# A change to a kernel

A Trainium2 kernel in raw Bass. Each change is traced through the code before it is run; then its result is given, and at the end why.

## The inputs

From the reference program:

~~~python
D_MODEL = 1024
BATCH = 1
SEQ = 1024
DEPTH = 2
DEC_BATCH = 8
DEC_SEQ = 4
PAST_LEN = 256
PAGE_SIZE = 128
N_A_LAYERS = DEPTH // 2
N_B_LAYERS = DEPTH - N_A_LAYERS
D_RNN = D_MODEL
N_LRU_BLOCKS = 8
LRU_BLOCK = D_RNN // N_LRU_BLOCKS
LRU_C = 8.0
CONV_A_WIDTH = 4
N_HEADS = 16
HEAD_DIM = D_MODEL // N_HEADS
D_FF = 3 * D_MODEL
CONV_F_WIDTH = 3
Q_BLOCK = 128
FORGET_BIAS_OFFSET = 3.0
RMS_EPS = 1e-6
kernel_name = "yoco_hawk_fox_convffn_step"
~~~

The reference program's inputs, by name, type and shape:

~~~text
x_prompt: float32 [1, 1024, 1024]
x_sample: float32 [8, 4, 1024]
cache_k: float32 [20, 128, 16, 64]
cache_v: float32 [20, 128, 16, 64]
cache_logf: float32 [20, 128, 16]
state_lru_h: float32 [1, 8, 1024]
state_lru_conv: float32 [1, 8, 3, 1024]
state_ffn_conv: float32 [2, 8, 2, 3072]
page_table: int32 [8, 2]
norm_a_g: float32 [1, 1024]
w_a_in: float32 [1, 1024, 2048]
conv_a_w: float32 [1, 4, 1024]
conv_a_b: float32 [1, 1024]
w_a_gate: float32 [1, 8, 128, 256]
b_a_gate: float32 [1, 8, 256]
lru_lambda: float32 [1, 1024]
w_a_out: float32 [1, 1024, 1024]
norm_f_g: float32 [2, 1024]
w_f_in: float32 [2, 1024, 6144]
conv_f_w: float32 [2, 3, 3072]
conv_f_b: float32 [2, 3072]
w_f_out: float32 [2, 3072, 1024]
norm_kv_g: float32 [1024]
w_kv: float32 [1024, 2064]
b_forget: float32 [16]
norm_b_g: float32 [1, 1024]
w_q: float32 [1, 1024, 1024]
w_o: float32 [1, 1024, 1024]
norm_out_g: float32 [1024]
~~~

## The kernel

This version passes the check below. Parts that the changes do not touch are left out, as marked.

~~~python
from contextlib import ExitStack
import numpy as np
import concourse.bass as bass
from concourse import mybir
F32 = mybir.dt.float32
F32R = mybir.dt.float32r
BF16 = mybir.dt.bfloat16
I32 = mybir.dt.int32
ALU = mybir.AluOpType
ACT = mybir.ActivationFunctionType
P = 128
D = 1024
KT = D // P
SEQ = 1024
DB, DS = 8, 4
NS = DB * DS
T = SEQ + NS
CH = T // 3
TAIL = SEQ - 2 * CH
NH, HD = 16, 64
NHP = NH // 2
PAST, PAGE = 256, 128
# ... lines 23 to 27 left out
NQB = SEQ // P
# ... lines 29 to 32 left out
DK = PAST + NS
YCHUNKS = [(0, 384), (384, 768), (768, 1056)]
B_CONSTS = 6 + DB * NPG
UNITS = 1 + 2 * NQB
# ... lines 37 to 40 left out
    return min(2 * n + 2, J_AOUT - 1)
J_FG = J_F0 + FSTEPS * FJ
J_QKV = J_FG + 1
J_O = J_QKV + 3 * NHP
J_F1 = J_O + KT
# ... lines 46 to 54 stand in the diff
    with ctx:
        base = (nc.sbuf_base + 31) // 32 * 32
        end = [base]
        def at(name, shape, dt, offset):
            return nc.alloc_sbuf_tensor_at(name, shape, dt, offset=offset)
# ... lines 60 to 64 left out
        def sem(name):
            return ctx.enter_context(nc.semaphore(name))
# ... lines 67 to 70 left out
        XH = at("XH", [P, KT, T], F32R, o_x)
        XL = at("XL", [P, KT, T], F32R, o_x + 4 * KT * T)
# ... lines 73 to 76 left out
        WR = at("WR", [P, 2, KT * P], F32, region(2 * KT * P))
        WH = at("WH", [P, 2, KT * P], F32R, region(2 * KT * P))
        WL = at("WL", [P, 2, KT * P], F32R, region(2 * KT * P))
        RS = at("RS", [P, T], F32, region(T))
# ... lines 81 to 84 left out
        ident = at("ident", [P, P], F32, region(P))
# ... lines 86 to 101 left out
        XCH = at("XCH", [P, T], F32R, o); o += 4 * T
        XCL = at("XCL", [P, T], F32R, o); o += 4 * T
        GWH = at("GWH", [P, KT, 2 * P], F32R, o); o += 8 * KT * P
        GWL = at("GWL", [P, KT, 2 * P], F32R, o); o += 8 * KT * P
        assert o <= end_x
        GWR = at("GWR", [P, KT, 2 * P], F32, o_xc)
        SQ = [GR[:, 0, :], GR[:, 1, :], GI[:, 0, :], GI[:, 1, :], TM[:, 0, :], TM[:, 1, :], U[:, 0, :], U[:, 1, :]]
# ... lines 109 to 129 left out
        QS = at("QS", [P, T], F32, o); o += 4 * T
        KS = at("KS", [P, T], F32, o); o += 4 * T
# ... lines 132 to 138 left out
        NF_last = at("NF_last", [P, SEQ], F32, o_y + 4 * T)
# ... lines 140 to 142 left out
        SB = at("SB", [P, 2, SEQ], F32, o); o += 8 * SEQ
# ... lines 144 to 147 left out
        VS = at("VS", [P, T], F32, o_p + 12 * SEQ)
        o += 12 * SEQ + 4 * T
        NF = at("NF", [P, SEQ], F32, o); o += 4 * SEQ
# ... lines 151 to 157 left out
        DM = at("DM", [2 * NS, DK], F32, o_c + 4 * 576)
# ... lines 159 to 161 left out
        C1 = at("C1", [P, DK], F32, o_p + 4 * DK)
        CN = at("CN", [NS, DK], F32, o_p + 8 * DK)
        LP = at("LP", [P, NPG, DB, NH], F32, o_p + 12 * DK)
        LNX = at("LNX", [NS, DB, NH], F32, o_p + 12 * DK + 4 * 256)
        ON16 = at("ON16", [NH, SEQ], F32, o_p + 12 * DK + 4 * 384)
        maskF = at("maskF", [P, P], F32, o_p + 8 * SEQ + 4 * 512)
        o_t = o_c + 4 * 864
        nmax = at("nmax", [P, UNITS], F32, o_t)
        lsum = at("lsum", [P, UNITS], F32, o_t + 4 * 32)
        linv = at("linv", [P, UNITS], F32, o_t + 4 * 64)
        bfg = at("bfg", [NH, 1], F32, o_t + 4 * 96)
        identB = at("identB", [P, P], BF16, o_t + 4 * 128)
        maskB = at("maskB", [P, P], BF16, o_t + 4 * 192)
        psum = ctx.enter_context(nc.psum_tensor("psum", [P, 8, 512], F32))
        def acc(slot):
# ... lines 177 to 183 stand in the diff
            return T_alt if c == NHP - 1 and v % 2 else T_ps
        def v_place(c):
            return T_alt if c == NHP - 1 else T_ps
        def pt_buf(bufs, c, d):
            return bufs[d % 2 if c == NHP - 1 else 0]
        def pt_unit(bufs, c, v):
            return pt_buf(bufs, c, (v - 1) // 2)[:, 0:UNIT_OF[v][1] + 1, v % 2, :]
        def t_blocks(c, v):
# ... lines 192 to 198 stand in the diff
        gain_ld, ones_ld, const_ld, gw_ld = sem("gain_ld"), sem("ones_ld"), sem("const_ld"), sem("gw_ld")
        x_ld = [sem(f"x_ld{n}") for n in range(KT)]
        raw_ld = [sem("raw_ld0"), sem("raw_ld1")]
        w_gained, w_hi, w_ready = sem("w_gained"), sem("w_hi"), sem("w_ready")
        job_done, acc_read = sem("job_done"), sem("acc_read")
        x_hi, x_lo, sq_done, sq_sum = sem("x_hi"), sem("x_lo"), sem("sq_done"), sem("sq_sum")
        ms_done, sqrt_done, rstd_ready = sem("ms_done"), sem("sqrt_done"), sem("rstd_ready")
        gw_hi, gw_lo, lam_step = sem("gw_hi"), sem("gw_lo"), sem("lam_step")
        a_pad, a_win, a_rows, a_conv = sem("a_pad"), sem("a_win"), sem("a_rows"), sem("a_conv")
        xc_done, xc_hi, xc_lo = sem("xc_done"), sem("xc_hi"), sem("xc_lo")
        gate_mm, gate_rd = sem("gate_mm"), sem("gate_rd")
        tanh_done, a0_done, m_done, mm2_done = sem("tanh_done"), sem("a0_done"), sem("m_done"), sem("mm2_done")
        a_done, root_done, ix_done, b_done = sem("a_done"), sem("root_done"), sem("ix_done"), sem("b_done")
        scan_done, hs_done, h_dec = sem("scan_done"), sem("hs_done"), sem("h_dec")
        sq_acc, root_ready, rc_ready, rs_t = sem("sq_acc"), sem("root_ready"), sem("rc_ready"), sem("rs_t")
        col_done = sem("col_done")
        rs_act, rs_dve, x_free = sem("rs_act"), sem("rs_dve"), sem("x_free")
        br_gelu, y_done, y_hi, y_lo = sem("br_gelu"), sem("y_done"), sem("y_hi"), sem("y_lo")
        a_out = sem("a_out")
        f_pad, f_par, f_win, f_rows = sem("f_pad"), sem("f_par"), sem("f_win"), sem("f_rows")
        f_c1, f_c2, f_c3, f_gelu = sem("f_c1"), sem("f_c2"), sem("f_c3"), sem("f_gelu")
        h_done, h_hi, h_lo, f_out = sem("h_done"), sem("h_hi"), sem("h_lo"), sem("f_out")
        b_const, fg_one, fg_step, fg_act = sem("b_const"), sem("fg_one"), sem("fg_step"), sem("fg_act")
        lf_ready, lf_out, nf_out = sem("lf_ready"), sem("lf_out"), sem("nf_out")
        lnt, lnx, df_mm, df_rd, qx_zero = sem("lnt"), sem("lnx"), sem("df_mm"), sem("df_rd"), sem("qx_zero")
        nf_ld, sel_ld, mask_ready = sem("nf_ld"), sem("sel_ld"), sem("mask_ready")
        logits_seen, probs_seen = sem("logits_seen"), sem("probs_seen")
        cc_ld = [sem(f"cc_ld{b}") for b in range(DB)]
        q_hi, q_lo, k_hi, k_lo, qd_done = sem("q_hi"), sem("q_lo"), sem("k_hi"), sem("k_lo"), sem("qd_done")
        v_t, v_hi, v_lo, vn_rd = sem("v_t"), sem("v_hi"), sem("v_lo"), sem("vn_rd")
# ... lines 229 to 234 stand in the diff
        y_mm, y_evicted, y_squared, y_summed = sem("y_mm"), sem("y_evicted"), sem("y_squared"), sem("y_summed")
        y_col, y_root, y_rcol, y_rs = sem("y_col"), sem("y_root"), sem("y_rcol"), sem("y_rs")
        def wait(eng, s, v):
            if not isinstance(v, int) or v > 0:
                eng.wait_ge(s, v)
# ... lines 240 to 252 left out
        def load_weights(sp, src, first, per=0, step=0):
            first, per, step = fixed(first, per, step)
            J, par, (n, _) = first + per * step, first % 2, shape_of(first)
            wait(sp, w_ready, J - 1)
            sp.dma_start(WR[:, par, 0:n], src).then_inc(raw_ld[par], 16)
        def hi_weights(act, first, per=0, step=0):
            first, per, step = fixed(first, per, step)
            if first >= J_END:
                return
            J, par, (n, gained) = first + per * step, first % 2, shape_of(first)
            if gained:
                act.wait_ge(w_gained, J - J_FG + 1)
            else:
                act.wait_ge(raw_ld[par], 16 * (first // 2 + 1 + per // 2 * step))
            wait(act, job_done, J - 1)
            nc.scalar.activation(WH[:, par, 0:n], WR[:, par, 0:n], ACT.Copy).then_inc(w_hi, 1)
        def lo_weights(dve, first, per=0, step=0):
            first, per, step = fixed(first, per, step)
            if first >= J_END:
                return
            J, par, (n, _) = first + per * step, first % 2, shape_of(first)
            dve.wait_ge(w_hi, J + 1)
            nc.vector.tensor_tensor(WL[:, par, 0:n], WR[:, par, 0:n], WH[:, par, 0:n].bitcast(F32),
                                    ALU.subtract).then_inc(w_ready, 1)
        def k_step(k, slot, wslot, xh, xl, nk, m=P):
            wh = WH[:, wslot, k * m:(k + 1) * m]
            wl = WL[:, wslot, k * m:(k + 1) * m]
            for w, x, part in ((wh, xh, 0), (wh, xl, 1), (wl, xh, 2)):
                for c in range(3):
                    mm = nc.tensor.matmul(psum[0:m, 3 * slot + c, 0:CH], w, x[:, k, c * CH:(c + 1) * CH],
                                          start=(k == 0 and part == 0), stop=(k == nk - 1 and part == 2),
                                          skip_group_check=True)
            return mm
        def job(pe, first, per, step, xh, xl, nk=KT, before_k=None, after_k=None, m=P, freed=None):
# ... lines 287 to 289 left out
            for k in range(nk):
                if before_k:
                    before_k(k)
                mm = k_step(k, par, par, xh, xl, nk, m)
# ... lines 294 to 335 left out
        def root(act, p):
            for c, (bank, a, b) in enumerate(PIECES):
                act.wait_ge(ms_done, 3 * (p - 1) + c + 1)
                nc.scalar.activation(RS[:, a:b], psum[:, bank, 0:b - a], ACT.Sqrt,
                                     bias=cvec[:, 0:1]).then_inc(sqrt_done, 1)
# ... lines 341 to 359 left out
        def scaled(dve, slot, out):
            return nc.vector.tensor_tensor(thirds(out), acc(slot), thirds(RS[:, :]), ALU.mult)
        block = ctx.enter_context(nc.Block())
        @block.sync
        def _(sp):
# ... lines 365 to 424 left out
            def load_cache(name, hp):
                for b in range(DB):
                    for g in range(NPG):
                        sp.dma_start(CC[:, b, g * PAGE:(g + 1) * PAGE],
                                     ins[name][page[NPG * b + g], hp]).then_inc(cc_ld[b], 16)
            load_cache("ck", 0)
            sp.dma_start(SEL[:, :], ins["sel"][0]).then_inc(sel_ld, 16)
            sp.wait_ge(lf_ready, 1)
            sp.dma_start(outs["logf"], VS[0:NH, :]).then_inc(lf_out, 16)
            sp.wait_ge(fg_step, 4)
            sp.dma_start(ins["nf"], KS[0:NH, 0:SEQ]).then_inc(nf_out, 16)
            sp.wait_ge(nf_out, 16)
            load_weights(sp, ins["wqkv"][1, 0], J_QKV + 3)
            sp.wait_ge(acc_read, J_QKV + 2)
            sp.dma_start(outs["k"][0], KS[:, :]).then_inc(k_out, 16)
            def keys_twice(c, t, h):
                kll = KLL1_last if c == NHP - 1 and h == 1 else KLL[h]
# ... lines 442 to 446 left out
                             ).then_inc(kl_dup, 16)
            def pair(c, t):
                hp, u0, last = c + 2 * t, UNITS * c + 2 * UNITS * t, c == NHP - 1
                if c == 0:
                    keys_twice(0, 0, 0)
# ... lines 452 to 458 stand in the diff
                load_cache("cv", hp)
                if not last:
                    sp.dma_start(SEL[:, :], ins["sel"][hp + 1]).then_inc(sel_ld, 16)
                    load_weights(sp, ins["wqkv"][hp + 1, 2], J_QKV + 3 * c + 5, 6, t)
                    sp.wait_ge(pv_done, PVS * c + 1 + 2 * PVS * t)
                    load_cache("ck", hp + 1)
                keys_twice(c, t, 1)
# ... lines 466 to 474 stand in the diff
                    load_weights(sp, ins["wqkv"][hp + 2, 0], J_QKV + 3 * c + 6, 6, t)
                if not last:
                    sp.wait_ge(acc_read, J_QKV + 3 * c + 5 + 6 * t)
# ... lines 478 to 483 stand in the diff
            ffn(1, 0)
            with sp.Fori(1, FSTEPS - 1) as step:
                ffn(1, step)
            ffn(1, FSTEPS - 1)
            for c, (a, b) in enumerate(YCHUNKS):
# ... lines 489 to 494 left out
            sp.wait_ge(k_out, 16 * NHP)
            sp.wait_ge(v_out, 16 * NHP)
            sp.wait_ge(lf_out, 16)
        @block.gpsimd
        def _(pool):
# ... lines 500 to 503 left out
            def conv_rows(n):
                wait(pool, xc_done, 2 * (n - 1))
# ... lines 506 to 548 left out
        def _(act):
# ... lines 550 to 562 left out
            for func, n in ((ACT.Exp, 1), (ACT.Ln, 2)):
                act.wait_ge(lam_step, n)
                nc.scalar.activation(clam[:, :, 0], clam[:, :, 0], func,
                                     bias=(0.0 if func == ACT.Exp else cvec[:, 1:2])).then_inc(lam_step, 1)
# ... lines 567 to 569 left out
            nc.scalar.activation(rcol[0:NS, 8:9], psum[0:NS, 6, 8:9], ACT.Sqrt,
                                 bias=cvec[0:NS, 0:1]).then_inc(root_ready, 1)
# ... lines 572 to 593 left out
            def coefficients(n, weights=None):
# ... lines 595 to 599 left out
                nc.scalar.activation(TM[:, n % 2, 0:SEQ], TM[:, n % 2, 0:SEQ], ACT.Identity,
                                     bias=cvec[:, 1:2], scale=-1.0).then_inc(a_done, 1)
# ... lines 602 to 700 left out
            def queries_hi(c, t, h):
# ... lines 702 to 704 left out
                nc.scalar.activation(QHL[h][HALF[h], :], QS[HALF[h], 0:SEQ], ACT.Copy).then_inc(q_hi, 1)
            def keys_hi(c, t, h):
                act.wait_ge(acc_read, J_QKV + 3 * c + 2 + 6 * t)
                if c > 0:
                    act.wait_ge(qk_done, UNITS * (c - 1) + 1 + (h + 1) * NQB + 2 * UNITS * t)
                    act.wait_ge(kh_dup, 16 * (2 * c - 1 + h) + 64 * t)
                nc.scalar.activation(KHH[h][HALF[h], :], KS[HALF[h], 0:SEQ], ACT.Copy).then_inc(k_hi, 1)
            def values_hi(c, t):
                wait(act, pv_done, PVS * c + 2 * PVS * t)
                act.wait_ge(v_t, 1 + 2 * c + 4 * t)
# ... lines 715 to 717 left out
                act.wait_ge(v_t, 2 + 2 * c + 4 * t)
                nc.scalar.activation(VN[:, :], O_ps[0:NS, 0:P], ACT.Copy).then_inc(vn_rd, 1)
            def pair(c, t):
                hp, u0 = c + 2 * t, UNITS * c + 2 * UNITS * t
                def jq(r):
                    return J_QKV + 3 * c + r, 6, t
                if c == 0:
                    queries_hi(0, 0, 0)
                    keys_hi(0, 0, 0)
# ... lines 727 to 733 stand in the diff
                    if v == K_SLOT and c < NHP - 1:
                        keys_hi(c + 1, t, 0)
# ... lines 736 to 742 stand in the diff
                        values_hi(c, t)
                    if v == 1:
                        act.wait_ge(t_done, u0 + v)
                        T0 = t_unit(c, 0)
                        nc.scalar.activation(PTD[:, 0:4 * NS], T0[:, 0:4 * NS], ACT.Copy)
                        nc.scalar.activation(PTD[0:NS, 4 * NS:6 * NS], T0[0:NS, 4 * NS:6 * NS],
                                             ACT.Copy).then_inc(pt_hi, 1)
                    elif 2 <= v <= UNITS:
                        act.wait_ge(t_done, u0 + v)
                        if v >= 4 and v % 2 == 0:
                            act.wait_ge(pv_done, PVS * c + v // 2 - (c == NHP - 1) + 2 * PVS * t)
                        nc.scalar.activation(pt_unit(PTH, c, v - 1), t_blocks(c, v - 1), ACT.Copy).then_inc(pt_hi, 1)
                    if v == 3:
                        act.wait_ge(pv_done, PVS * c + 1 + 2 * PVS * t)
                        for h in range(2):
                            o_d = O_ps[HALF[h], 0:2 * NS].rearrange("p (b h j) -> p b h j", h=2, j=DS)
                            last_ = nc.scalar.activation(X[HALF[h], hp, SEQ:T].rearrange("p (b j) -> p b j", j=DS),
                                                         o_d[:, :, h, :], ACT.Copy)
                        last_.then_inc(o_half, 1)
                    elif v >= 5 and v % 2:
                        d = (v - 5) // 2
                        h = UNIT_OF[2 * d + 2][0]
# ... lines 765 to 772 stand in the diff
                        o_split_hi(0)
                    if c == NHP - 1 and v == UNITS:
                        o_split_hi(1)
            def o_split_hi(d):
                nc.scalar.activation(YO[:, d, 0, :], X[:, d, :], ACT.Copy).then_inc(o_hi, 1)
            over_pairs(act, pair)
            o_split_hi(2)
            act.wait_ge(pv_done, PVS * NHP)
            act.wait_ge(v_out, 16 * NHP)
            for d in range(3, KT - 1):
                o_split_hi(d)
            act.wait_ge(o_half, PVS * NHP)
            act.wait_ge(o_read, NQB * NHP)
            o_split_hi(KT - 1)
            hi_weights(act, J_O + 1)
# ... lines 788 to 792 left out
            def y_sqrt(c):
# ... lines 794 to 797 left out
                nc.scalar.activation(rcol[:, col:col + full], bank[:, col:col + full], ACT.Sqrt,
                                     bias=cvec[:, 0:1]).then_inc(y_root, 1)
                if full < 3:
                    nc.scalar.activation(rcol[0:NS, 8:9], bank[0:NS, 8:9], ACT.Sqrt,
                                         bias=cvec[0:NS, 0:1]).then_inc(y_root, 1)
# ... lines 803 to 811 left out
        def _(pe):
            def stream_ready(p):
                return lambda k: pe.wait_ge(x_lo, KT * p + k + 1)
            def gate_chunk(n, c):
# ... lines 816 to 822 left out
                cols = slice(c * CH, (c + 1) * CH)
                for g in range(2):
                    wh, wl = GWH[:, n, g * P:(g + 1) * P], GWL[:, n, g * P:(g + 1) * P]
                    nc.tensor.matmul(psum[:, 6 + g, 0:CH], wh, XCH[:, cols], start=True, stop=False)
                    nc.tensor.matmul(psum[:, 6 + g, 0:CH], wh, XCL[:, cols], start=False, stop=False)
                    mm = nc.tensor.matmul(psum[:, 6 + g, 0:CH], wl, XCH[:, cols], start=False, stop=True)
# ... lines 829 to 838 left out
            for i in range(9):
                m = min(P, T - P * i)
                mm = nc.tensor.matmul(psum[0:m, 6, i:i + 1], SQ[0][:, P * i:P * i + m], ones[:, 0:1],
# ... lines 842 to 845 left out
            for i in range(8):
                mm = nc.tensor.transpose(psum[:, 7 - i // 4, P * (i % 4):P * (i % 4 + 1)],
# ... lines 848 to 853 left out
            for J in range(2, J_AOUT):
                n = J // 2 - 1 if J == 2 else (J - 1) // 2
                last = J == J_AOUT - 1
# ... lines 857 to 891 left out
            job(pe, J_QKV, 0, 0, XH, XL)
            job(pe, J_QKV + 1, 0, 0, XH, XL)
            pe.wait_ge(lf_ready, 1)
            pe.wait_ge(sqrt_done, 6)
            nc.tensor.transpose(psum[0:NS, 7, 0:NH], VS[0:NH, SEQ:T], ident[0:NH, 0:NH]).then_inc(lnt, 1)
            job(pe, J_QKV + 2, 0, 0, XH, XL)
            pe.wait_ge(acc_read, J_QKV + 3)
            pe.wait_ge(b_const, 16 * B_CONSTS)
            pe.wait_ge(lnx, 1)
            nc.tensor.matmul(S_ps[:, 0:DK], LP[:, 0, :, :].rearrange("p b h -> p (b h)"), C0[:, :],
                             start=True, stop=False)
            nc.tensor.matmul(S_ps[:, 0:DK], LP[:, 1, :, :].rearrange("p b h -> p (b h)"), C1[:, :],
                             start=False, stop=False)
            nc.tensor.matmul(S_ps[:, 0:DK], LNX[:, :, :].rearrange("p b h -> p (b h)"), CN[:, :],
# ... lines 906 to 923 stand in the diff
                    for kb in range(NQB):
                        mm = nc.tensor.transpose(v_place(c)[:, P * kb:P * (kb + 1)], VS[:, P * kb:P * (kb + 1)],
                                                 ident[:, :])
                    mm.then_inc(v_t, 1)
                    wait(pe, o_half, PVS * c + 2 * PVS * t)
                    wait(pe, o_read, NQB * c + 2 * NQB * t)
                    nc.tensor.transpose(O_ps[0:NS, 0:P], VS[:, SEQ:T], ident[:, :]).then_inc(v_t, 1)
                def logits(v):
                    if v > 0 or c > 0:
                        pe.wait_ge(s_read, u0 + v)
                    if v == 0:
                        pe.wait_ge(df_rd, 1)
                        pe.wait_ge(sel_ld, 16 * (c + 1) + 32 * t)
                        pe.wait_ge(qd_done, 4 * (c + 1) + 8 * t)
                        nc.tensor.matmul(S_ps[0:2 * NS, 0:DK], SEL[:, :], DFc[:, :], start=True, stop=False,
                                         skip_group_check=True)
# ... lines 940 to 943 left out
                        nc.tensor.matmul(S_ps[0:2 * NS, PAST:DK], QD[:, :, :, :].rearrange("p b h j -> p (b h j)"),
                                         KS[:, SEQ:T], start=False, stop=True,
                                         skip_group_check=True).then_inc(qk_done, 1)
                        return
                    h, i = UNIT_OF[v]
                    if v == 1:
                        pe.wait_ge(mask_ready, 2)
# ... lines 951 to 954 left out
                    q, n = slice(P * i, P * (i + 1)), P * (i + 1)
                    kll = KLL1_last if last and h == 1 else KLL[h]
                    for a in range(0, n, 512):
                        b = min(a + 512, n)
                        for y, part in ((KHH[h], 0), (kll, 1)):
                            nc.tensor.matmul(S_ps[:, a:b], QHL[h][:, q], y[:, a:b], start=(part == 0),
                                             stop=False, skip_group_check=True)
                    nc.tensor.matmul(S_ps[:, n - P:n], identB[:, :], maskB[:, :], start=False, stop=True,
                                     skip_group_check=True).then_inc(qk_done, 1)
                def turn(v):
                    to = t_unit(c, v)
                    if v == (1 if last else 0):
                        pe.wait_ge(v_lo, c + 1 + 2 * t)
                    if v == 0:
# ... lines 969 to 977 stand in the diff
                    if other == 0:
                        pe.wait_ge(pt_hi, u0 + 1)
                    elif other > 0:
                        pe.wait_ge(pt_lo, (UNITS - 1) * c + other + 2 * (UNITS - 1) * t)
# ... lines 982 to 988 stand in the diff
                    pe.wait_ge(vn_rd, c + 1 + 2 * t)
                    nc.tensor.matmul(O_ps[:, 0:2 * NS], VN[:, :], PTD[0:NS, 4 * NS:6 * NS],
                                     start=True, stop=False, skip_group_check=True)
                    for b in range(DB):
                        pe.wait_ge(cc_ld[b], 32 * (2 * c + 2) + 128 * t)
                        for g in range(NPG):
                            cols = slice(2 * NS * g + 2 * DS * b, 2 * NS * g + 2 * DS * (b + 1))
                            mm = nc.tensor.matmul(O_ps[:, 2 * DS * b:2 * DS * (b + 1)],
                                                  CC[:, b, PAGE * g:PAGE * (g + 1)], PTD[:, cols],
                                                  start=False, stop=(b == DB - 1 and g == NPG - 1),
                                                  skip_group_check=True)
                    mm.then_inc(pv_done, 1)
                def product(d):
# ... lines 1002 to 1010 stand in the diff
                        for y, part in ((pt_buf(PTH, c, d), 0), (pt_buf(PTL, c, d), 1)):
                            mm = nc.tensor.matmul(o_double(d)[:, P * b:2 * P], vv,
                                                  y[:, kb, b:2, :].rearrange("p a q -> p (a q)"),
                                                  start=(kb == 0 and part == 0), stop=(kb == i + 1 and part == 1),
                                                  skip_group_check=True)
                    mm.then_inc(pv_done, 1)
                if last:
# ... lines 1018 to 1020 left out
                    for v in range(1, UNITS + 2):
                        if v + 1 < UNITS:
                            logits(v + 1)
                        if v == 2:
                            decode_product()
                        if v <= UNITS:
                            turn(v - 1)
                        if v == UNITS + 1:
# ... lines 1029 to 1034 stand in the diff
                    return
                for v in range(UNITS + 2):
                    if v < UNITS:
# ... lines 1038 to 1044 stand in the diff
                    elif v >= 4 and v % 2 == 0:
                        product((v - 4) // 2)
                    if 1 <= v <= UNITS:
                        turn(v - 1)
            def o_k_step(k):
                pe.wait_ge(o_lo, k + 1)
                return k_step(k, J_O % 2, J_O % 2, YOH, YOL, KT)
            over_pairs(pe, pair)
            for k in range(1, KT):
                mm = o_k_step(k)
            mm.then_inc(job_done, 1)
            for d in range(1, KT):
                job(pe, J_O + d, 0, 0, YOH, YOL)
            ffn_layer(1)
            J, par = J_END - 1, (J_END - 1) % 2
            def y_columns(c):
# ... lines 1061 to 1063 left out
                for i in tiles:
                    m = min(P, b - P * i)
                    mm = nc.tensor.matmul(psum[0:m, 6 + c % 2, i:i + 1], RS[:, P * i:P * i + m], ones[:, 0:1],
                                          start=(i == tiles[0]), stop=(i == tiles[-1]), skip_group_check=True)
                mm.then_inc(y_col, 1)
            def y_spread(c):
                pe.wait_ge(y_rcol, c + 1)
                a, b = YCHUNKS[c]
                for i in range(a // P, (b + P - 1) // P):
                    m = min(P, b - P * i)
                    mm = nc.tensor.transpose(psum[:, 3 * (1 - par) + c, P * i - a:P * i - a + m],
# ... lines 1075 to 1078 left out
            for c, (a, b) in enumerate(YCHUNKS):
                for k in range(FT):
                    wh, wl = WH[:, par, k * P:(k + 1) * P], WL[:, par, k * P:(k + 1) * P]
                    for w, h, part in ((wh, FYH, 0), (wh, FYL, 1), (wl, FYH, 2)):
                        mm = nc.tensor.matmul(psum[:, 3 * par + c, 0:b - a], w, h[:, k, a:b],
                                              start=(k == 0 and part == 0), stop=(k == FT - 1 and part == 2),
                                              skip_group_check=True)
# ... lines 1086 to 1095 left out
        def _(dve):
# ... lines 1097 to 1174 left out
            def branch_in(n):
                J = branch_job(n)
# ... lines 1177 to 1245 left out
            for d in range(KT):
                J = J_AOUT + d
# ... lines 1248 to 1329 left out
            nc.vector.scalar_tensor_tensor(lf, zf, -1.0, zf, ALU.mult, ALU.min).then_inc(fg_step, 1)
# ... lines 1331 to 1334 left out
            nc.vector.tensor_tensor_scan(KS[0:NH, 0:SEQ], ON16[:, :], lf[:, 0:SEQ], 0.0,
                                         ALU.mult, ALU.add).then_inc(fg_step, 1)
            dve.wait_ge(fg_step, 3)
            nc.vector.tensor_scalar(KS[0:NH, 0:SEQ], KS[0:NH, 0:SEQ], -1.0 / SCALE, None,
                                    ALU.mult).then_inc(fg_step, 1)
            dve.wait_ge(job_done, J_QKV + 1)
            scaled(dve, J_QKV % 2, QS[:, :]).then_inc(acc_read, 1)
            lo_weights(dve, J_FG + 3)
            nc.vector.memset(QXd[:, :, :], 0.0).then_inc(qx_zero, 1)
            nc.vector.memset(QD[:, :, :, :], 0.0).then_inc(qx_zero, 1)
            dve.wait_ge(job_done, J_QKV + 2)
            dve.wait_ge(nf_out, 16)
            scaled(dve, (J_QKV + 1) % 2, KS[:, :]).then_inc(acc_read, 1)
            lo_weights(dve, J_FG + 4)
# ... lines 1349 to 1359 stand in the diff
            nc.vector.tensor_copy(DFc[:, :], S_ps[:, 0:DK]).then_inc(df_rd, 1)
            dve.wait_ge(qx_zero, 2)
            dve.wait_ge(f_out, 32 * FSTEPS)
            def decode_queries(c, t):
                wait(dve, qk_done, UNITS * (c - 1) + 1 + 2 * UNITS * t if c else 0)
                for h in range(2):
                    q = QS[HALF[h], SEQ:T].rearrange("p (b j) -> p b j", j=DS)
                    nc.vector.tensor_copy(QXd[HALF[h], :, DS * h:DS * (h + 1)], q).then_inc(qd_done, 1)
                    nc.vector.tensor_copy(QD[HALF[h], :, h, :], q).then_inc(qd_done, 1)
            def queries_lo(c, t, h):
                dve.wait_ge(q_hi, 2 * c + 1 + h + 4 * t)
                nc.vector.tensor_tensor(QHL[h][HALF[1 - h], :], QS[HALF[h], 0:SEQ],
                                        QHL[h][HALF[h], :].bitcast(F32), ALU.subtract).then_inc(q_lo, 1)
            def keys_lo(c, t, h):
                dve.wait_ge(k_hi, 2 * c + 1 + h + 4 * t)
                if c > 0:
                    dve.wait_ge(kl_dup, 16 * (2 * c - 1 + h) + 64 * t)
                if c == NHP - 1 and h == 1:
                    dve.wait_ge(q_lo, 2 * NHP)
                    dve.wait_ge(qd_done, 4 * NHP)
                kll = KLL1_last if c == NHP - 1 and h == 1 else KLL[h]
                nc.vector.tensor_tensor(kll[HALF[h], :], KS[HALF[h], 0:SEQ],
                                        KHH[h][HALF[h], :].bitcast(F32), ALU.subtract).then_inc(k_lo, 1)
# ... lines 1383 to 1387 left out
            def add_halves(c, t, d):
                h = UNIT_OF[2 * d + 2][0]
                x = out_double(d, c + 2 * t)
                dve.wait_ge(o_half, PVS * c + d + 2 + 2 * PVS * t)
                nc.vector.tensor_tensor(x, o_double(d)[HALF[h], :], x, ALU.add).then_inc(o_read, 1)
            def pair(c, t):
                hp, u0 = c + 2 * t, UNITS * c + 2 * UNITS * t
                if c == 0:
                    decode_queries(0, 0)
                    queries_lo(0, 0, 0)
                    keys_lo(0, 0, 0)
                else:
                    v_in(c, t)
# ... lines 1401 to 1420 stand in the diff
                        dve.wait_ge(v_out, 16 * (c + 1) + 32 * t)
# ... lines 1422 to 1432 stand in the diff
                            maximum(v)
                        if v == 1:
# ... lines 1435 to 1482 stand in the diff
                dve.wait_ge(job_done, J_O + d + 1)
                nc.vector.tensor_tensor(thirds(X[:, d, :]), acc((J_O + d) % 2), thirds(XH[:, d, :].bitcast(F32)),
                                        ALU.add).then_inc(acc_read, 1)
                lo_weights(dve, J_O + d + 2)
                dve.wait_ge(acc_read, J_O + d + 1)
                nc.vector.tensor_tensor(X[:, d, :], X[:, d, :], XL[:, d, :].bitcast(F32),
# ... lines 1489 to 1539 left out
    first = np.where(t[:, None] <= keys[None, :], -1.0 / SCALE, 0.0)
# ... lines 1541 to 1567 left out
def kernel(x_prompt, x_sample, cache_k, cache_v, cache_logf, state_lru_h, state_lru_conv, state_ffn_conv,
# ... lines 1569 to 1616 left out
    ins = {n: nc.dram_tensor(f"in_{n}", v.shape, mybir.dt.from_np(v.dtype), kind="ExternalInput").ap()
           for n, v in arrays.items()}
    ins["nf"] = nc.dram_tensor("nf_scratch", (NH, SEQ), F32).ap()
# ... lines 1620 to 1623 left out
    def rows(y):
# ... lines 1625 to 1638 left out
~~~

## The check

Each version is built for the chip and then run in the instruction-level simulator with its race detector on. The run must end, and the outputs must be finite and agree with the reference within bounds. A version can fail by a data race, a semaphore race, a deadlock, NaN or inf, wrong values, a read of memory that it has not written, or a refusal by the build. The simulator fills memory that was never written with NaN and refuses most reads of bytes that still belong to an earlier tile.

## Change 1, to the kernel above

~~~diff
--- before.py
+++ after.py
@@ -46,9 +46,11 @@
 J_END = J_F1 + FSTEPS * FJ
 BLOCKS = [7, 6, 1, 0, 5, 4, 3, 2]
 UNIT_OF = [None] + [(h, i) for h in range(2) for i in BLOCKS]
-SPLIT_SLOTS = [1, 7, 14]
+HI_SLOTS = [3, 7, 13]
+LO_SLOTS = [4, 7, 14]
 Q_SLOT, K_SLOT = 11, 15
-KSTEPS = [2, 1, 1, 1, 2, 1] + [1] * 6 + [2, 1, 1, 1, 1, 2, 2]
+STEPS = [4, 3, 2, 4, 5, 4, 3, 4, 3, 4, 3, 5, 4, 4, 3, 4, 3, 5, 5]
+CHUNKS = [(r, ch) for r in range(3) for ch in ((2, 1, 0) if r == 2 else (0, 1, 2))]
 PVS = 1 + NQB
 def hybrid_step_kernel(nc, ins, outs):
     ctx = ExitStack()
@@ -177,7 +179,9 @@
             return psum[:, 3 * slot:3 * slot + 3, 0:CH]
         S_ps = psum[:, 0:2, :].rearrange("p a b -> p (a b)")
         O_ps = psum[:, 2, :]
+        A_ps = [psum[:, 3, 0:CH], psum[:, 4, 0:CH]]
         T_alt = psum[:, 3:5, :].rearrange("p a b -> p (a b)")
+        O_odd = psum[:, 5, :]
         T_ps = psum[:, 6:8, :].rearrange("p a b -> p (a b)")
         HALF = [slice(0, HD), slice(HD, P)]
         def t_unit(c, v):
@@ -192,7 +196,17 @@
             i = UNIT_OF[v][1]
             return t_unit(c, v)[:, 0:P * (i + 1)].rearrange("p (k q) -> p k q", q=P)
         def o_double(d):
-            return O_ps[:, 2 * P * (d % 2):2 * P * (d % 2 + 1)]
+            return (O_ps if d % 2 else O_odd)[:, 0:2 * P]
+        def sb(c, v):
+            if c < NHP - 1:
+                return SB[:, v % 2, :]
+            return (SB[:, 0, :], SB[:, 1, :], WR[:, (J_O + 1) % 2, :])[v % 3]
+        def bias_of(c, v):
+            if v == 0:
+                return DM
+            if v <= NQB:
+                return NF
+            return NF_last if c == NHP - 1 else WR[:, (J_QKV + 3 * c + 5) % 2, :]
         def out_double(d, hp):
             h, i = UNIT_OF[2 * d + 2]
             return X[HALF[h], hp, P * i:P * (i + 2)]
@@ -229,6 +243,7 @@
         qk_done, s_read, e_done, rl_done = sem("qk_done"), sem("s_read"), sem("e_done"), sem("rl_done")
         p_norm, t_done, pt_hi, pt_lo = sem("p_norm"), sem("t_done"), sem("pt_hi"), sem("pt_lo")
         pv_done, o_half, o_read = sem("pv_done"), sem("o_half"), sem("o_read")
+        qkv_mm, qkv_rd = sem("qkv_mm"), sem("qkv_rd")
         k_out, v_out, kh_dup, kl_dup = sem("k_out"), sem("v_out"), sem("kh_dup"), sem("kl_dup")
         o_hi, o_lo, res_done = sem("o_hi"), sem("o_lo"), sem("res_done")
         yo_done, y_out = sem("yo_done"), sem("y_out")
@@ -452,7 +467,8 @@
                 sp.wait_ge(acc_read, J_QKV + 3 * c + 3 + 6 * t)
                 sp.dma_start(outs["v"][hp], VS[:, :]).then_inc(v_out, 16)
                 wait(sp, s_read, u0)
-                sp.dma_start(NF[:, :], ins["nf"][2 * hp, :].partition_broadcast(P)).then_inc(nf_ld, 16)
+                if c == 0:
+                    sp.dma_start(NF[:, :], ins["nf"][0, :].partition_broadcast(P)).then_inc(nf_ld, 16)
                 if not last:
                     load_weights(sp, ins["wqkv"][hp + 1, 1], J_QKV + 3 * c + 4, 6, t)
                 sp.wait_ge(qk_done, u0 + 1)
@@ -466,9 +482,12 @@
                 if last:
                     sp.wait_ge(k_out, 16 * NHP)
                 else:
+                    sp.wait_ge(w_ready, J_QKV + 3 * c + 6 + 6 * t)
+                sp.dma_start(bias_of(c, 1 + NQB)[:, 0:SEQ],
+                             ins["nf"][2 * hp + 1, :].partition_broadcast(P)).then_inc(nf_ld, 16)
+                if not last:
                     sp.wait_ge(s_read, u0 + 1 + NQB)
-                sp.dma_start((NF_last if last else NF)[:, :],
-                             ins["nf"][2 * hp + 1, :].partition_broadcast(P)).then_inc(nf_ld, 16)
+                    sp.dma_start(NF[:, :], ins["nf"][2 * hp + 2, :].partition_broadcast(P)).then_inc(nf_ld, 16)
                 if c == NHP - 2:
                     load_weights(sp, ins["wo"][0], J_O)
                 elif not last:
@@ -478,6 +497,7 @@
                     sp.dma_start(outs["k"][hp + 1], KS[:, :]).then_inc(k_out, 16)
                     keys_twice(c + 1, t, 0)
             over_pairs(sp, pair)
+            sp.wait_ge(t_done, UNITS * NHP - 2)
             for d in range(1, KT):
                 load_weights(sp, ins["wo"][d], J_O + d)
             sp.wait_ge(job_done, J_O + 1)
@@ -727,7 +747,7 @@
                 for v in range(UNITS + 3):
                     if v == 2:
                         queries_hi(c, t, 1)
-                    if v == 3:
+                    if v == (3 if c == NHP - 1 else 4):
                         keys_hi(c, t, 1)
                     if v == Q_SLOT and c < NHP - 1:
                         queries_hi(c + 1, t, 0)
@@ -736,7 +756,7 @@
                     if v < UNITS:
                         rows, n = (2 * NS, DK) if v == 0 else (P, P * (UNIT_OF[v][1] + 1))
                         act.wait_ge(s_read, u0 + v + 1)
-                        nc.scalar.activation(SB[0:rows, v % 2, 0:n], SB[0:rows, v % 2, 0:n], ACT.Exp,
+                        nc.scalar.activation(sb(c, v)[0:rows, 0:n], sb(c, v)[0:rows, 0:n], ACT.Exp,
                                              bias=nmax[0:rows, v:v + 1], scale=-1.0,
                                              accum_out=lsum[0:rows, v:v + 1]).then_inc(e_done, 1)
                     if v == 0:
@@ -765,8 +785,8 @@
                         act.wait_ge(pv_done, PVS * c + d + 2 + 2 * PVS * t)
                         nc.scalar.activation(out_double(d, hp), o_double(d)[HALF[1 - h], :],
                                              ACT.Copy).then_inc(o_half, 1)
-                    if v in SPLIT_SLOTS and c < NHP - 1:
-                        hi_weights(act, *jq(4 + SPLIT_SLOTS.index(v)))
+                    if v in HI_SLOTS and c < NHP - 1:
+                        hi_weights(act, *jq(4 + HI_SLOTS.index(v)))
                     if c == NHP - 1 and v == UNITS - 1:
                         act.wait_ge(qk_done, UNITS * NHP)
                         act.wait_ge(k_out, 16 * NHP)
@@ -906,18 +926,30 @@
                              start=False, stop=True).then_inc(df_mm, 1)
             def pair(c, t):
                 u0, last = UNITS * c + 2 * UNITS * t, c == NHP - 1
-                steps = [] if last else [(r, k) for r in range(3) for k in range(KT)]
+                steps = [] if last else [(n, k) for n in range(len(CHUNKS)) for k in range(KT)]
+                def bank_free(n):
+                    if n < 2:
+                        pe.wait_ge(acc_read, J_QKV + 3 * (c + 1) + 6 * t)
+                    elif n % 3 == 1:
+                        pe.wait_ge(acc_read, J_QKV + 3 * (c + 1) + n // 3 + 6 * t)
+                    else:
+                        pe.wait_ge(qkv_rd, 6 * c + 2 * ((n - 2) // 3) + (n - 2) % 3 + 1 + 12 * t)
                 def project():
-                    if not steps:
-                        return
-                    r, k = steps.pop(0)
+                    n, k = steps.pop(0)
+                    r, ch = CHUNKS[n]
                     first = J_QKV + 3 * (c + 1) + r
+                    if n % 3 == 0 and k == 0:
+                        pe.wait_ge(w_ready, first + 1 + 6 * t)
                     if k == 0:
-                        pe.wait_ge(w_ready, first + 1 + 6 * t)
-                        pe.wait_ge(acc_read, first + 6 * t)
-                    mm = k_step(k, 1, first % 2, XH, XL, KT)
+                        bank_free(n)
+                    wh = WH[:, first % 2, k * P:(k + 1) * P]
+                    wl = WL[:, first % 2, k * P:(k + 1) * P]
+                    for w, y, part in ((wh, XH, 0), (wh, XL, 1), (wl, XH, 2)):
+                        mm = nc.tensor.matmul(A_ps[(c + n) % 2], w, y[:, k, ch * CH:(ch + 1) * CH],
+                                              start=(k == 0 and part == 0), stop=(k == KT - 1 and part == 2),
+                                              skip_group_check=True)
                     if k == KT - 1:
-                        mm.then_inc(job_done, 1)
+                        mm.then_inc(job_done if n % 3 == 2 else qkv_mm, 1)
                 def values():
                     pe.wait_ge(acc_read, J_QKV + 3 * c + 3 + 6 * t)
                     wait(pe, pt_lo, (UNITS - 1) * (c + 2 * t))
@@ -969,9 +1001,9 @@
                         wait_apart(pe, p_norm, u0 + v + 1, probs_seen)
                         for g in range(2):
                             nc.tensor.transpose(to[:, 2 * NS * g:2 * NS * (g + 1)],
-                                                SB[0:2 * NS, 0, PAGE * g:PAGE * (g + 1)],
+                                                sb(c, 0)[0:2 * NS, PAGE * g:PAGE * (g + 1)],
                                                 ident[0:2 * NS, 0:2 * NS])
-                        nc.tensor.transpose(to[0:NS, 4 * NS:6 * NS], SB[0:2 * NS, 0, PAST:DK],
+                        nc.tensor.transpose(to[0:NS, 4 * NS:6 * NS], sb(c, 0)[0:2 * NS, PAST:DK],
                                             ident[0:2 * NS, 0:2 * NS]).then_inc(t_done, 1)
                         return
                     other = v - 2 if last else v - 1
@@ -982,7 +1014,7 @@
                     pe.wait_ge(p_norm, u0 + v + 1)
                     for kb in range(UNIT_OF[v][1] + 1):
                         mm = nc.tensor.transpose(to[:, P * kb:P * (kb + 1)],
-                                                 SB[:, v % 2, P * kb:P * (kb + 1)], ident[:, :])
+                                                 sb(c, v)[:, P * kb:P * (kb + 1)], ident[:, :])
                     mm.then_inc(t_done, 1)
                 def decode_product():
                     pe.wait_ge(pt_hi, u0 + 1)
@@ -1002,9 +1034,10 @@
                     v = 2 * d + 2
                     h, i = UNIT_OF[v]
                     pe.wait_ge(pt_lo, (UNITS - 1) * c + v + 2 * (UNITS - 1) * t)
-                    if d == 0:
+                    if d == 1:
                         pe.wait_ge(o_half, PVS * c + 1 + 2 * PVS * t)
-                    wait(pe, o_read, NQB * c + d + 2 * NQB * t if c or d else 0)
+                    elif c or d:
+                        pe.wait_ge(o_read, NQB * c + d - 1 + 2 * NQB * t)
                     for kb in range(i + 2):
                         b = 0 if kb <= i else 1
                         vv = VV[:, kb, 2 * h:2 * h + 2, :].rearrange("p a d -> p (a d)")
@@ -1029,6 +1062,7 @@
                             pe.wait_ge(w_ready, J_O + 1)
                             pe.wait_ge(acc_read, J_O)
                             pe.wait_ge(pt_lo, (UNITS - 1) * NHP - 1)
+                            pe.wait_ge(o_read, NQB * NHP - 1)
                             o_k_step(0)
                         if v >= 4 and v % 2 == 0:
                             product((v - 4) // 2)
@@ -1038,7 +1072,7 @@
                         logits(v)
                     if v == 0:
                         values()
-                    for _ in range(KSTEPS[v]):
+                    for _ in range(STEPS[v]):
                         project()
                     if v == 2:
                         decode_product()
@@ -1349,11 +1383,22 @@
             dve.wait_ge(lnt, 1)
             nc.vector.tensor_copy(LNX[:, :, :], psum[0:NS, 7, 0:NH].unsqueeze(1).to_broadcast([NS, DB, NH])
                                   ).then_inc(lnx, 1)
+            def chunk_in(c, t, n, out):
+                r, ch = CHUNKS[n]
+                if n % 3 == 2:
+                    dve.wait_ge(job_done, J_QKV + 3 * (c + 1) + r + 1 + 6 * t)
+                else:
+                    dve.wait_ge(qkv_mm, 6 * c + 2 * r + n % 3 + 1 + 12 * t)
+                cols = slice(ch * CH, (ch + 1) * CH)
+                nc.vector.tensor_tensor(out[:, cols], A_ps[(c + n) % 2], RS[:, cols], ALU.mult
+                                        ).then_inc(acc_read if n % 3 == 2 else qkv_rd, 1)
             def v_in(c, t):
-                dve.wait_ge(job_done, J_QKV + 3 * c + 3 + 6 * t)
-                wait(dve, v_t, 2 * c + 4 * t)
-                wait(dve, v_out, 16 * c + 32 * t)
-                scaled(dve, 1, VS[:, :]).then_inc(acc_read, 1)
+                if c == 0:
+                    dve.wait_ge(job_done, J_QKV + 3)
+                    scaled(dve, 1, VS[:, :]).then_inc(acc_read, 1)
+                    return
+                chunk_in(c - 1, t, 7, VS)
+                chunk_in(c - 1, t, 8, VS)
             dve.wait_ge(lf_out, 16)
             v_in(0, 0)
             dve.wait_ge(df_mm, 1)
@@ -1401,20 +1446,19 @@
                     add_halves(c - 1, t, NQB - 1)
                 def maximum(v):
                     rows, n = (2 * NS, DK) if v == 0 else (P, P * (UNIT_OF[v][1] + 1))
-                    bias = DM if v == 0 else NF_last if c == NHP - 1 and v > NQB else NF
-                    wait(dve, t_done, u0 + max(v - 1, 0))
+                    wait(dve, t_done, u0 + max(v - 2 if c == NHP - 1 else v - 1, 0))
                     if v in (1, 1 + NQB):
                         dve.wait_ge(nf_ld, 16 * (2 * c + 1 + (v > 1)) + 64 * t)
                     wait_apart(dve, qk_done, u0 + v + 1, logits_seen)
                     nc.vector.tensor_tensor_reduce(
-                        SB[0:rows, v % 2, 0:n], S_ps[0:rows, 0:n], bias[0:rows, 0:n],
+                        sb(c, v)[0:rows, 0:n], S_ps[0:rows, 0:n], bias_of(c, v)[0:rows, 0:n],
                         -SCALE, 3.0e38, ALU.add, ALU.min, nmax[0:rows, v:v + 1]).then_inc(s_read, 1)
                 def normalise(v):
                     rows, n = (2 * NS, DK) if v == 0 else (P, P * (UNIT_OF[v][1] + 1))
                     dve.wait_ge(e_done, u0 + v + 1)
                     nc.vector.reciprocal(linv[0:rows, v:v + 1], lsum[0:rows, v:v + 1]).then_inc(rl_done, 1)
                     dve.wait_ge(rl_done, u0 + v + 1)
-                    nc.vector.tensor_scalar(SB[0:rows, v % 2, 0:n], SB[0:rows, v % 2, 0:n],
+                    nc.vector.tensor_scalar(sb(c, v)[0:rows, 0:n], sb(c, v)[0:rows, 0:n],
                                             linv[0:rows, v:v + 1], None, ALU.mult).then_inc(p_norm, 1)
                 def probs_lo(v):
                     if v == 1:
@@ -1422,11 +1466,6 @@
                     dve.wait_ge(pt_hi, u0 + v + 1)
                     nc.vector.tensor_tensor(pt_unit(PTL, c, v), t_blocks(c, v), pt_unit(PTH, c, v).bitcast(F32),
                                             ALU.subtract).then_inc(pt_lo, 1)
-                def spread(v):
-                    if v == 2:
-                        queries_lo(c, t, 1)
-                    if v == 3:
-                        keys_lo(c, t, 1)
                 if c == NHP - 1:
                     for v in range(UNITS + 4):
                         if v < UNITS:
@@ -1435,48 +1474,54 @@
                             values_lo(c, t)
                         if 1 <= v <= UNITS:
                             normalise(v - 1)
+                        if v >= 6 and v % 2 == 0:
+                            add_halves(c, t, (v - 6) // 2)
                         if v == UNITS + 1:
                             o_split_lo(0)
-                        if v == UNITS + 3:
-                            o_split_lo(1)
-                        if v >= 6 and v % 2 == 0:
-                            add_halves(c, t, (v - 6) // 2)
                         if 3 <= v <= UNITS + 1:
                             probs_lo(v - 2)
-                        spread(v)
+                        if v == 2:
+                            queries_lo(c, t, 1)
+                        if v == 3:
+                            keys_lo(c, t, 1)
                     return
                 for v in range(UNITS + 1):
                     if v < UNITS:
                         maximum(v)
-                    if v - 1 in SPLIT_SLOTS:
-                        lo_weights(dve, J_QKV + 3 * c + 4 + SPLIT_SLOTS.index(v - 1), 6, t)
-                    if v == 5:
-                        dve.wait_ge(job_done, J_QKV + 3 * c + 4 + 6 * t)
-                        scaled(dve, 1, QS[:, :]).then_inc(acc_read, 1)
-                    if v < UNITS:
                         normalise(v)
-                    if v == 12:
-                        dve.wait_ge(job_done, J_QKV + 3 * c + 5 + 6 * t)
-                        dve.wait_ge(k_out, 16 * (c + 1) + 32 * t)
-                        scaled(dve, 1, KS[:, :]).then_inc(acc_read, 1)
                     if v == 0:
                         values_lo(c, t)
                     if v >= 2:
                         probs_lo(v - 1)
                     if v >= 5 and v % 2:
                         add_halves(c, t, (v - 5) // 2)
-                    spread(v)
+                    if v == 2:
+                        queries_lo(c, t, 1)
+                    if v in (3, 5, 8):
+                        chunk_in(c, t, (3, 5, 8).index(v), QS)
+                    if v == 5:
+                        keys_lo(c, t, 1)
+                    if v in LO_SLOTS:
+                        lo_weights(dve, J_QKV + 3 * c + 4 + LO_SLOTS.index(v), 6, t)
+                    if v == 9:
+                        dve.wait_ge(k_out, 16 * (c + 1) + 32 * t)
+                    if v in (9, 12, 13):
+                        chunk_in(c, t, 3 + (9, 12, 13).index(v), KS)
                     if v == Q_SLOT:
                         queries_lo(c + 1, t, 0)
                         decode_queries(c + 1, t)
                     if v == K_SLOT:
                         keys_lo(c + 1, t, 0)
+                    if v == UNITS - 1:
+                        dve.wait_ge(v_out, 16 * (c + 1) + 32 * t)
+                        dve.wait_ge(pv_done, PVS * c + 6 + 2 * PVS * t)
+                        chunk_in(c, t, 6, VS)
             def o_split_lo(d):
                 dve.wait_ge(o_hi, d + 1)
                 nc.vector.tensor_tensor(YO[:, d, 1, :], X[:, d, :], YO[:, d, 0, :].bitcast(F32),
                                         ALU.subtract).then_inc(o_lo, 1)
             over_pairs(dve, pair)
-            for d in range(2, KT):
+            for d in range(1, KT):
                 o_split_lo(d)
             lo_weights(dve, J_O + 1)
             for d in range(KT):
~~~

### Trace

1. Hunks in order.
 - Constants: HI_SLOTS, LO_SLOTS, STEPS and CHUNKS replace SPLIT_SLOTS and KSTEPS.
 - PSUM views: `A_ps` banks 3 and 4, `O_odd` bank 5. `o_double` alternates banks 2 and 5. `sb` gives the last pair a third buffer in WR. `bias_of` puts the second bias in WR.
 - New semaphores `qkv_mm`, `qkv_rd`.
 - SP: NF is loaded directly only at c=0. The second bias goes to WR after `w_ready`, the next NF after `s_read`, all on `nf_ld`. A `t_done` wait precedes the `wo` loads.
 - ACT: keys_hi moves to slot 4, weights to HI_SLOTS.
 - PE: the projection goes chunk by chunk in one bank; product waits change; `o_read` wait before `o_k_step(0)`.
 - DVE: `chunk_in`, new `v_in`, `t_done` with v-2 on the last pair, reordered slots.

2. Sizes. UNITS = 17, NQB = 8, so the normal PE loop has 19 trips. STEPS cumulates to 4, 7, 9, 13, 18, 22, 25, 29, 32, 36, 39, 44, 48, 52, 55, 59, 62, 67, 72. CHUNKS × KT = 72, so `steps.pop` never meets an empty list and nothing remains.

3. Bank reuse in `A_ps[(c + n) % 2]`. n=2 needs n=0 read: `qkv_rd` 6c+1. n=3 needs n=1: 6c+2. n=5 needs n=3: 6c+3. n=6 needs n=4: 6c+4. n=8 needs n=6: 6c+5. n=4 and n=7 need n=2 and n=5, which carry `acc_read`. Across pairs, (c+8) and (c+1)+1 share a bank, and n<2 waits for the old value chunk through `acc_read`. All counts agree with the increments.

4. Can PE and DVE block each other?
 - n=2 starts at step 17 (PE v=4) and needs chunk 0, read at DVE v=3; that trip needs only turn(2), at PE v=3.
 - n=3 starts at step 25 (PE v=6), needing chunk 1 from DVE v=5, whose latest need is turn(4) at PE v=5.
 - n=4 starts at step 33 (v=9), needing DVE v=8. n=6 starts at step 49 (v=13), needing DVE v=12. n=8 starts at step 65 (v=17), needing DVE v=16, where `pv_done` PVS*c+6 is product(4), at PE v=12.
 - Each need lies behind instructions PE has already issued. No cycle appears.

5. Weight slots. LO slot 4 finishes job J_QKV+3c+4, giving `w_ready` J_QKV+3c+5, what r=1 asks. LO slot 7 gives +6, what r=2 asks and what SP asks before the WR bias. HI slot 7 waits `job_done` +4, produced by n=2 at step 24 (PE v=6). HI slot 13 waits +5, produced by n=5 at step 48 (v=12). These close.

6. Bias bytes in WR. Slot (J_QKV+3c+5)%2 is written only after both splits of that job. The next raw load there is J_QKV+3(c+1)+4, issued after `wait(sp, s_read, u0)` of the next pair, so after every bias read. That closes the WAR on WR.

7. Last pair. J_QKV is odd, so J_O is odd and (J_O+1)%2 = 0. Units 2, 5, 8, 11, 14 use WR slot 0. `t_done` UNITS*NHP-2 = 134 = 119+15 is turn(14), the last of them, before J_O+1 loads. With three buffers, maximum(v) must follow turn(v-3), whose count is u0+v-2, as written. Bank 5: `o_k_step(0)` writes banks 3-5; d=6 is the last user of bank 5, and `o_read` 63 is its read. DVE does add_halves(6) before `o_split_lo(0)` at v=18 and product(7) is not needed for it, so no cycle here.

8. Who counts on `nf_ld`? In pair 0: NF[0] gives 16; the WR bias brings 32; NF for head 2 brings 48. DVE waits 16*(2c+1) at v=1 and 16*(2c+2) at v=9, so 16 and 32. Question: can the third DMA be in flight while the wait for 32 is open?
 - SP issues `sp.dma_start(bias_of(c, 1 + NQB)...).then_inc(nf_ld, 16)` after `w_ready` +6, thus after DVE's v=7 trip splits.
 - SP then has `sp.wait_ge(s_read, u0 + 1 + NQB)`, i.e. u0+9, and issues the NF DMA, also `.then_inc(nf_ld, 16)`.
 - `s_read` u0+9 is reached by maximum(8). Only maximum(9), the next trip, executes `dve.wait_ge(nf_ld, 16 * (2 * c + 2))`.
 So the NF DMA waits for nothing that follows completion of the bias DMA. Neither SP nor DVE waits on `nf_ld` between them. At c=0, `nf_ld` may stand at 16+10 from the bias and receive 6 from the NF DMA, reaching 32 with part of the WR bias unlanded.

9. Does the shared SP queue close it? The Trainium skill, in its DMA page, states that two DMAs on one queue are not ordered in completion, and that two in flight on one semaphore can satisfy a wait early. The wait can thus be met by differing increments, and the reduce can read WR bytes not ordered after their write. For the old text, the second bias was issued after `s_read` u0+9 and the following NF only after `s_read` of the next u0, so maximum(9) had already taken its wait between them. That separation is gone.

10. Is it the same for the other overlap, NF next against the following WR bias? DVE takes its v=1 wait before its v=7 split, and the WR bias needs `w_ready` +6 from that split, so those two are apart. In the last pair, NF_last is issued after the decode product, behind logits(3) and `s_read` u0+3, hence after the v=1 wait. Only the bias/NF-next pair overlaps, in every pair c=0..6.

11. Other new accesses. VS chunk 6 waits `v_out` and `pv_done`, which follow the transposes of VS. QS chunk 0 at v=3 follows queries_lo at v=2, which waited `q_hi`. KS chunk 3 at v=9 follows `k_out` and keys_lo at v=5. The products use `o_read` count d-1, matching the two alternating banks; d=1 waits for ACT's decode read of bank 2. The contents of `keys_twice` are left out and are not relied upon.

12. Weighing. No cycle, wrong count or bank clash emerges. The fault is on `nf_ld`: from pair 0 on, the wait before unit 9 can be met by increments of two unordered DMAs. It is structural, although a favourable timing might land the right data. The forecast is that the race detector objects to the semaphore first; a data race on the WR bias is the neighbouring description.

Verdict before the run: it fails with a semaphore race (chance of passing: 14 in 100).

### Result

The version failed with a semaphore race.

~~~text
SemaphoreRace: DVE (I-20700) waits for semaphore $186 nf_ld >= 32, which can be met by SP (I-950) (incremented it to 32) and also by SP (I-952) (incremented it to 48): on hardware the wait may pass after either.
~~~

## Trying a fix

Step 8 found it: the wait is DVE's `nf_ld` >= 32 for unit 9 of pair 0; I-950 is the bias load to 32, I-952 the following NF load to 48. The NF load must be ordered after that wait, which `s_read` at `u0 + 2 + NQB` supplies.

~~~diff
--- before.py
+++ after.py
@@ -487,5 +487,5 @@
                              ins["nf"][2 * hp + 1, :].partition_broadcast(P)).then_inc(nf_ld, 16)
                 if not last:
-                    sp.wait_ge(s_read, u0 + 1 + NQB)
+                    sp.wait_ge(s_read, u0 + 2 + NQB)
                     sp.dma_start(NF[:, :], ins["nf"][2 * hp + 2, :].partition_broadcast(P)).then_inc(nf_ld, 16)
                 if c == NHP - 2:
~~~

Count `u0 + 10` comes from `maximum(9)`, which runs after DVE's `nf_ld` wait, so the increment to 48 can no longer serve it. The bias load is issued earlier on SP, and logits(9) need nothing SP issues later, so no cycle appears. Later weight and key transfers are issued later, but their consumers sit at slots 11, 13 and 15. The remaining risk is a data race or wrong count in the reordered slots, hidden by the first fault. Chance of passing: 84 in 100.

The patched version passed the check.

The race on `nf_ld` is gone, and no second fault showed. The patch cures: the next NF load now follows the wait it could have met, at the price of its overlap with `maximum(9)`. The forecast's "their consumers sit at slots 11, 13 and 15" is wrong: of printed waits in that pair, only slot 13's takes a later-issued transfer; `k_out` is awaited at the next pair's v = 9. The forecast's claim that logits(9) need nothing SP issues later rested in part on lines 951 to 954, which are left out; the run's end bears out only that no deadlock arose. The patched version was not run on a chip.

## Why change 1 failed

The deciding rule is in the Trainium skill's DMA page: two DMAs in flight on one semaphore can satisfy a wait before the first has fully landed, whatever the queue. Before the change, the next NF load stood behind the next pair's `wait(sp, s_read, u0)`, so DVE had already taken its wait. On a chip, DVE could read old WR words as bias. A chip was not run.

The trace in hindsight. The forecast was right. Step 8 decided it, with step 9 supplying the DMA rule.

Step 4 is false in "that trip needs only turn(2)": DVE's v = 3 trip also waits for `qk_done` u0+4 and for `qkv_mm`. PE supplies both by its v = 3, so the absence of a cycle stands.

Step 10 is unsupported in "NF_last is issued after the decode product": the printed `pv_done` wait is inside `if not last`. For the last pair the printed SP waits before that DMA are `acc_read`, `s_read` u0, `qk_done` u0+1 and `k_out`; the rest lies in the left-out body of `keys_twice`, so that closure rested on unseen lines.

Step 11 is false for `v_out` in "which follow the transposes of VS": the store that raises `v_out` waits only for the `acc_read` of VS and is not ordered after PE's transposes. `v_out` guards the store's own read of VS; the `pv_done` wait is the one that follows the transposes, so the write of chunk 6 is still covered.

The patched version settles the doubts about banks, weight slots and deadlock for the simulator only.

To carry over. When a load is moved earlier so that two DMAs may be in flight together, check whether they increment one semaphore and whether, for every wait meant for the first, the second is ordered after that wait or after the increments that it counts; being on one queue does not separate their counts.
